# A change to a kernel

A Trainium2 kernel in raw Bass. Each change is traced through the code before it is run; then its result is given, and at the end why.

## The inputs

From the reference program:

~~~python
D_MODEL = 1024
BATCH = 1
SEQ = 256
DEPTH = 2
N_EVEN = (DEPTH + 1) // 2
N_ODD = DEPTH // 2
A_WIDTH = D_MODEL // 2
A_GROUP = 128
A_GROUPS = A_WIDTH // A_GROUP
A_CHUNK = 128
LN_EPS = 1e-5
B_WIDTH = D_MODEL // 2
B_HEAD = 64
B_HEADS = B_WIDTH // B_HEAD
LORA_W = 64
LORA_A = 64
LORA_G = 128
GN_EPS = 64e-5
SHIFT_W = 3 * B_WIDTH + LORA_W + LORA_A + LORA_G
EVEN_IN = 2 * A_WIDTH + SHIFT_W
C_HEAD = 64
C_HEADS = D_MODEL // C_HEAD
C_PATTERNS = ((128, 1), (512, 4), (2048, 16))
Q_BLOCK = 128
NEG_INF = -1e30
D_FF = 2816
CONV_WIDTH = 3
RMS_EPS = 1e-6
N_EVEN_2 = (DEPTH + 1) // 2
N_ODD_2 = DEPTH // 2
N_SUB = 3
FFN_RES = 0.5
D_FF_2 = ((8 * D_MODEL // 3 + 127) // 128) * 128
POOL_WINDOWS = (2, 4, 8, 16)
POOL_GROUPS = len(POOL_WINDOWS)
POOL_DIM = D_MODEL // 2
POOL_GROUP_DIM = POOL_DIM // POOL_GROUPS
D_SSM = D_MODEL
SSD_HEADDIM = 64
SSD_HEADS = D_SSM // SSD_HEADDIM
SSD_GROUPS = 2
D_STATE = 128
CONV_K = 4
CONV_DIM = D_SSM + 2 * SSD_GROUPS * D_STATE
def setup_inputs(seed=0):
    out = dict(first_inputs(seed))
    for name, value in second_inputs(seed + 1).items():
        if name != "x":
            out[name + "_2"] = value
    for name, value in third_inputs(seed + 2).items():
        if name != "x":
            out[name + "_3"] = value
    return out
def setup_inputs(seed=0):
    import zlib
    import numpy as np
    out = dict(_drawn_inputs(seed))
    spreads = {}
    factors = {'ev_ln_g': 5.213,
     'ev_ln_b': 4.75,
     'ev_b_s': 3.521,
     'ev_w2': 6.523,
     'ev_a0': 2.914,
     'ev_k_k': 8.0,
     'ev_k_a': 6.025,
     'ev_gn_g': 6.441,
     'ev_gn_b': 5.47,
     'od_norm': 8.0,
     'pool_scale_2': 5.388,
     'ssd_conv_b_2': 6.823,
     'ssd_d_2': 6.97,
     'ssd_norm_g_2': 3.486,
     'mla_q_norm_g_2': 8.0,
     'mla_kv_norm_g_2': 7.605,
     'gla_out_norm_3': 3.205,
     'conv_b_3': 4.033}
    for name, (base, spread) in spreads.items():
        noise = np.random.default_rng([zlib.crc32(name.encode()), seed]).standard_normal(out[name].shape)
        drawn = base * np.exp(spread * noise) if base else spread * noise
        out[name] = jnp.asarray(drawn.astype(out[name].dtype))
    for name, factor in factors.items():
        out[name] = (out[name] * factor).astype(out[name].dtype)
    return out
~~~

## The kernel

This version passes the check below. Parts that the changes do not touch are left out, as marked.

~~~python
from contextlib import ExitStack
import numpy as np
import concourse.bass as bass
from concourse import mybir
F32 = mybir.dt.float32
F32R = mybir.dt.float32r
I32 = mybir.dt.int32
ALU = mybir.AluOpType
ACT = mybir.ActivationFunctionType
P = 128
T = 256
NCH = T // P
D = 1024
KD = D // P
DFF = 2816
KF = DFF // P
TILES = 16
UNIT = TILES * P
SLOTS = 3
HALF_E = float(np.exp(-0.5))
STREAM = [
# ... lines 22 to 29 left out
UNITS = 0
# ... lines 31 to 99 left out
class Steps:
# ... lines 101 to 107 left out
    def at(self, name):
        return self.known[name] if self.known is not None else 1
def three_blocks(nc, dram, out, counts):
    S = Steps(counts)
    stack = ExitStack()
    with stack:
        def sb(name, shape, dt=F32):
            return stack.enter_context(nc.sbuf_tensor(name, shape, dt))
        def sem(name):
            return stack.enter_context(nc.semaphore(name))
        ring = sb("ring", [P, SLOTS, UNIT])
        w_hi = sb("w_hi", [P, SLOTS, UNIT], F32R)
        w_lo = sb("w_lo", [P, SLOTS, UNIT], F32R)
        x = sb("x", [P, KD, T])
        h_hi = sb("h_hi", [P, KD, T], F32R)
# ... lines 123 to 129 stand in the diff
        const = sb("const", [P, NCONST])
        mod = sb("mod", [P, 144])
        modg = sb("modg", [P, 48])
        modr = sb("modr", [P, 48])
        mixed_size = 21504
        with ExitStack() as over:
            g_hi = over.enter_context(nc.sbuf_tensor("g_hi", [P, KF, T], F32R))
            g_lo = over.enter_context(nc.sbuf_tensor("g_lo", [P, KF, T], F32R))
            zs = over.enter_context(nc.sbuf_tensor("zs", [P, 2, 2, T], F32))
            acc = over.enter_context(nc.sbuf_tensor("acc", [P, 2, 2, T], F32))
            sil = over.enter_context(nc.sbuf_tensor("sil", [P, 2, T], F32))
            gf = over.enter_context(nc.sbuf_tensor("gf", [P, 2, T], F32))
        with ExitStack() as over:
            over.enter_context(nc.sbuf_tensor("below", [P, mixed_size - 8 * T], F32))
            e_hi = over.enter_context(nc.sbuf_tensor("e_hi", [P, 4, T], F32R))
            e_lo = over.enter_context(nc.sbuf_tensor("e_lo", [P, 4, T], F32R))
        mix = sb("mix", [P, mixed_size])
        ps = [stack.enter_context(nc.psum_tensor(f"ps{i}", [P, 512], F32)) for i in range(8)]
        w_full = [sem(f"w_full{i}") for i in range(SLOTS)]
        hi_ready, unit_done = sem("hi_ready"), sem("unit_done")
        lo_ready = [sem(f"lo_ready{i}") for i in range(SLOTS)]
# ... lines 151 to 159 left out
        def after(name):
            return steps[name.split(":")[0]], S.at(name)
        def step(name):
            S.mark(name)
            return steps[name.split(":")[0]], 1
# ... lines 165 to 182 left out
        ones, ident, blk64, tri = C("ones"), C("ident"), C("blk64"), C("tri", 256)
        eps_at = {e: const[:, CCOL["eps"] + j:CCOL["eps"] + j + 1] for e, j in EPS_COL.items()}
        order = [n for n, _, _ in STREAM]
# ... lines 186 to 189 left out
        for name in order:
# ... lines 191 to 193 left out
        def hi(act, n, i=0):
            if not isinstance(i, int) or n < UNITS:
# ... lines 196 to 198 left out
                act.activation(w_hi[:, n % SLOTS], ring[:, n % SLOTS], ACT.Copy).then_inc(hi_ready, 1)
        def lo(dve, n, i=0):
            if not isinstance(i, int) or n < UNITS:
# ... lines 202 to 207 stand in the diff
            return pe.matmul(o, w[1], a_hi, start=False, stop=last, **kw)
        def a_unit(pe, n, bank, i=0, blocks=2, ks=KD, parts=None):
# ... lines 210 to 228 stand in the diff
                for k in range(ks):
                    c = (2 * k + b) * P
                    done = product(pe, ps[bank][:, b * T:(b + 1) * T], (w_hi[:, s, c:c + P], w_lo[:, s, c:c + P]),
                                   h_hi[:, k], h_lo[:, k], k == 0, k == ks - 1)
            done.then_inc(unit_done, 1)
        def a_unit_by_token(pe, n, bank):
            pe.wait_ge(lo_ready[n % SLOTS], n // SLOTS + 1)
            s = n % SLOTS
            for c in range(NCH):
                o = ps[bank][:, c * T:(c + 1) * T]
                for k in range(KD):
                    t = slice(c * P, (c + 1) * P)
                    wh, wl = w_hi[:, s, k * T:(k + 1) * T], w_lo[:, s, k * T:(k + 1) * T]
# ... lines 242 to 245 left out
        def b_unit(pe, n, i, a_hi, a_lo, first, last, tag=None):
            pe.wait_ge(lo_ready[n % SLOTS], n // SLOTS + 1 + i)
# ... lines 248 to 251 left out
            for kk, b in tiles:
                c = (8 * kk + b) * P
                done = product(pe, ps[2 + b // 2][:, (b % 2) * T:(b % 2 + 1) * T],
                               (w_hi[:, s, c:c + P], w_lo[:, s, c:c + P]), a_hi(kk), a_lo(kk),
                               first and kk == 0 and b % 2 == 0, last and kk == 1 and b % 2 == 1,
                               skip_group_check=True)
# ... lines 258 to 260 left out
        def norm_act(act, tag, src, kb, size, eps, ready, shift=None, dst=0, split=True, between=None):
            norm_act_squares(act, tag, src, kb, eps, ready, dst)
            if between:
                between()
            norm_act_root(act, tag, size, eps)
            if split:
                norm_act_parts(act, tag, kb, shift, dst)
        def norm_act_squares(act, tag, src, kb, eps, ready, dst=0):
            act.activation(root[:, 2:3], eps_at[eps], ACT.Sqrt)
            for q in range(kb // 2):
                for w in ready(q):
                    act.wait_ge(*w)
                act.activation(hf[:, dst + 2 * q:dst + 2 * q + 2], src[:, 2 * q:2 * q + 2],
# ... lines 274 to 280 stand in the diff
                act.wait_ge(*after(f"dve:{tag}.h{k}"))
                src, dest = hf[:, dst + k], h_hi[:, dst + k]
                done = act.activation(dest, src, ACT.Copy) if shift is None else \
                    act.activation(dest, src, ACT.Identity, bias=shift(k))
                done.then_inc(*step(f"act:{tag}.hi{k}"))
# ... lines 286 to 317 stand in the diff
                                         scalar=gain(k), in1=rstd_over, op0=ALU.mult,
                                         op1=ALU.mult).then_inc(*step(f"dve:{tag}.h{k}"))
            for q in range(kb // 2 if split else 0):
                dve.wait_ge(*after(f"act:{tag}.hi{2 * q + 1}"))
                k = dst + 2 * q
                if shift is None:
                    done = dve.tensor_tensor(h_lo[:, k:k + 2], hf[:, k:k + 2], h_hi[:, k:k + 2], ALU.subtract)
                else:
                    for j in range(2):
# ... lines 327 to 334 stand in the diff
                                             x[:, 2 * q:2 * q + 2], ALU.add)
                else:
                    for b in range(2):
                        done = dve.scalar_tensor_tensor(out=x[:, 2 * q + b], in0=ps[2 + q][:, b * T:(b + 1) * T],
# ... lines 339 to 344 stand in the diff
                    pe.wait_ge(*after(waits[l]))
                far = 2 * l >= KD
                end = l == count[name] - 1
# ... lines 348 to 353 stand in the diff
        def b_stage_dve(dve, name, owed=0):
            for l in range(count[name] - owed):
                lo(dve, BASE[name] + l + SLOTS)
        def groups(eng, name, first, number, body):
# ... lines 358 to 361 left out
            turns = (number - peel) // 3
            if turns > 1:
                with eng.Fori(0, turns, 1) as i:
                    for j in range(3):
                        body(b + first + peel + j, i)
                peel += 3 * turns
            for l in range(first + peel, first + number):
                body(b + l, 0)
        def a_stage_pe(pe, name, parts, ch, by_token=0, half_last=False, ks=KD, before={}):
# ... lines 371 to 412 left out
        MODS = {"ffn0": 0, "ffn1": 1, "ffn2": 2, "ffn3": 3}
        FFN_TURNS = 9
# ... lines 415 to 417 left out
        def mod_dve(dve, f, j, i):
            dve.wait_ge(m_full[j], 16 * (FFN_TURNS * f + 1) + i * 16)
            for b in range(2):
                done = dve.tensor_tensor_reduce(out=m_ring[:, j, b], in0=m_ring[:, j, b], in1=m_cs, scale=1.0, scalar=0.0,
                                                op0=ALU.mult, op1=ALU.add, accum_out=m_sum[:, 2 * j + b:2 * j + b + 1])
            done.then_inc(m_done, 1)
            if j == 1:
                dve.wait_ge(m_done, 2 * FFN_TURNS * f + 2 + i * 2)
                dve.tensor_tensor(mod[:, bass.ds(36 * f + i * 4, 4)], m_sum[:],
                                  vec[:, bass.ds(VCOL["mod_b_2"] + 36 * f + i * 4, 4)], ALU.add).then_inc(m_part, 1)
                dve.wait_ge(m_part, FFN_TURNS * f + 1 + i)
# ... lines 429 to 435 left out
            dve.wait_ge(*after(f"dve:mod{l}"))
        def ffn_order(eng, name, up, down):
# ... lines 438 to 444 stand in the diff
                up(2 * j, b + 3 * j - 1, 0), up(2 * j + 1, b + 3 * j, 0), down(j - 1, b + 3 * j + 1, 0)
            down(10, b + 32, 0)
        def ffn_pe(pe, name, parts):
            f = int(name[3:])
            conv = name in conv_ffns
            def up(m, n, i):
# ... lines 451 to 455 left out
                a_unit(pe, n, m % 2, i, parts=parts if m == 0 else None)
# ... lines 457 to 462 left out
        def ffn_act(act, name):
            f = int(name[3:])
            conv = name in conv_ffns
            def up(m, n, i):
                e = m % 2
                act.wait_ge(unit_done, n + 1 + i * 3)
                if conv:
# ... lines 470 to 473 left out
                    for half in range(2):
                        done = act.activation(acc[:, e, half], ps[e][:, half * T:(half + 1) * T], ACT.Identity,
                                              scale=vat("fcw" + name[3:], 88 + 22 * half + m + i * 2),
# ... lines 477 to 487 left out
                dst = g_hi[:, m] if isinstance(i, int) else g_hi[:, m + 2 * i]
                act.activation(dst, gf[:, e], ACT.Copy).then_inc(ghi_done, 1)
# ... lines 490 to 498 left out
        def ffn_dve(dve, name):
            f = int(name[3:])
            conv = name in conv_ffns
            def up(m, n, i):
                e = m % 2
                if conv:
# ... lines 505 to 507 left out
                    for half in range(2):
                        dve.scalar_tensor_tensor(out=acc[:, e, half, 1:T], in0=zs[:, e, half, 0:T - 1],
                                                 scalar=vat("fcw" + name[3:], 44 + 22 * half + m + i * 2),
                                                 in1=acc[:, e, half, 1:T], op0=ALU.mult,
                                                 op1=ALU.add).then_inc(taps_done, 1)
                    for half in range(2):
                        dve.wait_ge(taps_done, k + half + 1 + i * 8)
                        dve.scalar_tensor_tensor(out=acc[:, e, half, 2:T], in0=zs[:, e, half, 0:T - 2],
                                                 scalar=vat("fcw" + name[3:], 22 * half + m + i * 2),
                                                 in1=acc[:, e, half, 2:T], op0=ALU.mult,
                                                 op1=ALU.add).then_inc(taps_done, 1)
                if m % 2 == 0:
                    lo(dve, n + SLOTS, i)
                dve.wait_ge(silu_done, 22 * f + m + 1 + i * 2)
                if 22 * f + m >= 2:
                    dve.wait_ge(glo_done, 22 * f + m - 1 + i * 2)
                if conv:
# ... lines 525 to 534 stand in the diff
                if j == 10 and name in ("ffn1", "ffn3"):
                    mod_gains(dve, MODS[name] // 2)
            ffn_order(dve, name, up, down)
        def ffn_pool(pool, name):
            f = int(name[3:])
            def up(m, n, i):
                pool.wait_ge(ghi_done, 22 * f + m + 1 + i * 2)
# ... lines 542 to 547 stand in the diff
        EB, EW = 5632, 9216
        ev_raw = carve(0, 22, T)
        ORDER = (12, 13, 4, 5, 6, 7, 0, 1, 2, 3, 8, 9, 10, 11)
# ... lines 551 to 794 left out
        def head_over(pe, tag, first):
# ... lines 796 to 801 left out
            done.then_inc(*step(f"pe:{tag}over"))
# ... lines 803 to 819 left out
        def ev_act_early(act):
            raw, pm = ev_raw, ev_pm
            for l in range(EV_UNITS):
# ... lines 823 to 826 left out
                if 3 <= l < 10:
                    act.wait_ge(z_free, zbase["ev_in"] + l)
                    for b in ORDER[2 * l - 6:2 * l - 4]:
                        act.activation(pm[:, b], raw[:, raw_of[b]], ACT.Copy, scale=omu[:, b:b + 1]).then_inc(*step(f"act:ev.p{b}"))
# ... lines 831 to 841 left out
                if l == 6:
                    act.wait_ge(*after("dve:ev.kk0"))
                    act.wait_ge(unit_done, BASE["ev_in"] + 1)
                    act.activation(hf[:, 0:4], ev_kk, ACT.Square).then_inc(*step("act:ev.kksq"))
# ... lines 846 to 853 left out
                if l == 8:
                    act.wait_ge(*after("dve:ev.kkm"))
                    act.activation(hroot[:, 0], hroot[:, 0], ACT.Sqrt).then_inc(*step("act:ev.kkr"))
                    act.wait_ge(*after("pe:ev.cum"))
                    act.wait_ge(*after("dve:ev.p9"))
                    for b in range(4):
                        done = act.activation(ev_e1[:, b].rearrange("p c e t -> p (c e t)"), ps[3 + b][:], ACT.Exp,
                                              scale=-HALF_E)
# ... lines 862 to 865 left out
                if l == 10:
                    act.wait_ge(*after("pe:ev.f"))
                    act.activation(ev_f, ps[7][:, 0:4], ACT.Exp, scale=-HALF_E).then_inc(*step("act:ev.f"))
# ... lines 869 to 872 left out
        def ev_act(act):
# ... lines 874 to 902 left out
            act.activation(hf[:, 0:4], ev_oc, ACT.Square).then_inc(*step("act:ev.osq"))
# ... lines 904 to 910 left out
        def ev_dve_early(dve):
            raw, pm = ev_raw, ev_pm
            for l in range(EV_UNITS):
# ... lines 914 to 923 left out
                if l == 5:
# ... lines 925 to 929 left out
                    dve.reciprocal(rstd[:], rms[:]).then_inc(*step("dve:ev.lrstd"))
                    dve.wait_ge(*after("dve:ev.lrstd"))
                    dve.tensor_tensor(ev_xc, ev_xc, by_block(rstd[:], 4), ALU.mult).then_inc(*step("dve:ev.v1"))
# ... lines 933 to 937 left out
                if l == 7:
# ... lines 939 to 943 left out
                    dve.tensor_tensor(pm[:, 4:8], pm[:, 4:8], hf[:, 4:8], ALU.mult).then_inc(*step("dve:ev.k"))
                if l == 8:
# ... lines 946 to 954 left out
                    dve.reciprocal(hroot[:, 1], hroot[:, 0]).then_inc(*step("dve:ev.krs"))
# ... lines 956 to 968 left out
        def ev_dve(dve):
# ... lines 970 to 988 left out
            dve.tensor_tensor(h_lo[:, 0:4], ev_ya, h_hi[:, 0:4], ALU.subtract).then_inc(*step("dve:ev.yalo"))
            for m in range(16):
# ... lines 991 to 996 left out
                dve.tensor_tensor(ev_m4[m // 8][:, m % 8].rearrange("p (f e) t -> p f e t", f=2),
                                  bank(6 + m % 2, 2, 2, P), tri2.unsqueeze(1).broadcast_to([P, 2, 2, P]), ALU.mult).then_inc(*step(f"dve:ev.m4_{m}"))
# ... lines 999 to 1045 left out
            dve.reciprocal(hroot[:, 1], hroot[:, 0]).then_inc(*step("dve:ev.ors"))
# ... lines 1047 to 1059 left out
            for j in range(2):
                dve.wait_ge(*after(f"act:ev.ybhi{j}"))
                dve.tensor_tensor(h_lo[:, 4 + 2 * j:6 + 2 * j], ev_yb[:, 2 * j:2 * j + 2], h_hi[:, 4 + 2 * j:6 + 2 * j],
                                  ALU.subtract).then_inc(*step(f"dve:ev.yblo{j}"))
# ... lines 1064 to 1071 left out
        norm_of = {
# ... lines 1073 to 1088 left out
        last_unit = dict(ffn_last)
        for a, b in (("ev", "ev_out"), ("dil", "od_out"), ("ssd", "ab_out"), ("mla", "mla_o"), ("gla", "mix_out")):
            if b in BASE:
                last_unit[a] = BASE[b] + count[b] - 1
# ... lines 1093 to 1100 left out
        def ev_all_pe(pe):
            ev_pe_early(pe)
            ev_pe(pe)
            b_stage_pe(pe, "ev_out", ["dve:ev.yalo", None, "dve:ev.yblo0", "dve:ev.yblo1"], "ev")
        def ev_all_act(act):
            ev_act_early(act)
            ev_act(act)
            b_stage_act(act, "ev_out", owed=1)
# ... lines 1109 to 1115 stand in the diff
            return ps[i % 4][:, 0:P], ps[i % 4][:, P:3 * P]
        def att_pe(pe, a):
# ... lines 1118 to 1120 left out
            for k in range(n + 3):
                if k < n:
# ... lines 1123 to 1127 left out
                    for j in range(last + 1):
                        for c in range(NCH):
                            for e, h in enumerate(pair):
                                q, key = terms[e][j]
                                done = pe.matmul(scores_of(h)[c], q[:, c * P:(c + 1) * P], key[:, 0:(c + 1) * P],
                                                 start=j == 0 and c == 0, stop=j == last, skip_group_check=True)
                    done.then_inc(*step(f"pe:{t}.s{k}"))
                m = k - 3
                if m >= 0:
                    pe.wait_ge(*after(f"act:{t}.pt{m}"))
                    if m % 2 == 0 and m >= 4:
                        pe.wait_ge(*after(f"dve:{t}.lo{m // 2 - 2}"))
# ... lines 1140 to 1159 left out
        def att_act(act, a):
            t, n = a["tag"], a["heads"] // 2
            for k in range(1, n + 4):
# ... lines 1163 to 1180 left out
                if m >= 0 and m % 2 == 1:
                    j = m // 2
                    act.wait_ge(*after(f"pe:{t}.o{m}"))
                    act.activation(h_hi[:, 2 * j:2 * j + 2], bank(6 + j % 2, 2, T), ACT.Copy).then_inc(*step(f"act:{t}.hi{j}"))
        def att_dve(dve, a):
            t, n = a["tag"], a["heads"] // 2
            for k in range(n + 3):
                if k < n:
# ... lines 1189 to 1191 left out
                    for h in (2 * k, 2 * k + 1):
                        for c in range(NCH):
                            done = dve.tensor_tensor_reduce(out=att_rows(a, h, c), in0=scores_of(h)[c], in1=a["bias"](h, c),
                                                            scale=1.0, scalar=-3e38, op0=ALU.add, op1=ALU.max,
# ... lines 1196 to 1201 left out
                if 0 <= m < n:
                    pair = slice(2 * m, 2 * m + 2)
                    dve.wait_ge(*after(f"act:{t}.e{m}"))
                    dve.reciprocal(a["st"][:, 3, pair], a["st"][:, 2, pair]).then_inc(*step(f"dve:{t}.r{m}"))
# ... lines 1206 to 1212 left out
                if m >= 0 and m % 2 == 1:
                    j = m // 2
                    dve.wait_ge(*after(f"act:{t}.hi{j}"))
                    dve.tensor_tensor(h_lo[:, 2 * j:2 * j + 2], bank(6 + j % 2, 2, T), h_hi[:, 2 * j:2 * j + 2],
                                      ALU.subtract).then_inc(*step(f"dve:{t}.lo{j}"))
# ... lines 1218 to 1227 left out
        dil = {
            "tag": "dil.att", "heads": 16, "scale": 0.125,
# ... lines 1230 to 1234 left out
        def dil_pe(pe):
# ... lines 1236 to 1238 left out
            b_stage_pe(pe, "od_out", att_parts(dil), "dil")
        def dil_act(act):
# ... lines 1241 to 1243 left out
            b_stage_act(act, "od_out", owed=1)
        def dil_dve(dve):
# ... lines 1246 to 1252 stand in the diff
        ml_k = carve(5632, 8, T)
        ml_v = carve(7680, NCH, D)
# ... lines 1255 to 1260 left out
        mla = {
            "tag": "mla.att", "heads": 16, "scale": float(1 / np.sqrt(96)),
# ... lines 1263 to 1269 left out
        def mla_pe(pe):
            for l in range(5):
                if l >= 3:
                    pe.wait_ge(z_free, zbase["mla_in"] + l - 2)
# ... lines 1274 to 1282 stand in the diff
                src = ml_in[:, 8] if j == 4 else ml_q[:, 8 + j]
                done = pe.matmul(bank(2 + j // 2, 2, T)[:, j % 2], ml_rot, src, start=True, stop=True)
            done.then_inc(*step("pe:mla.rot"))
            for w in ("act:mla.kv.hi1", "dve:mla.kv.lo0"):
                pe.wait_ge(*after(w))
            n = BASE["ukv"]
            pe.wait_ge(lo_ready[n % SLOTS], n // SLOTS + 1)
            for c in range(NCH):
                for half in range(2):
                    o = ps[6 * c + half][:]
                    for kk in range(2):
                        t = slice(c * P, (c + 1) * P)
                        e = kk * D + half * 512
                        wh, wl = w_hi[:, n % SLOTS, e:e + 512], w_lo[:, n % SLOTS, e:e + 512]
# ... lines 1297 to 1304 left out
        def mla_act(act):
# ... lines 1306 to 1319 left out
            act.wait_ge(*after("dve:mla.q.rstd"))
# ... lines 1321 to 1325 left out
            act.activation(ml_cos, ml_ang, ACT.Sin, scale=0.5).then_inc(*step("act:mla.sin"))
            act.wait_ge(unit_done, BASE["ukv"] + 1)
            for c in range(NCH):
                for half in range(2):
                    done = act.activation(ml_v[:, c, 512 * half:512 * half + 512], ps[6 * c + half][:], ACT.Copy)
# ... lines 1331 to 1335 left out
            for j in range(2):
                hi(act, BASE["ukv"] + j + SLOTS)
            att_act(act, mla)
            b_stage_act(act, "mla_o", owed=1)
        def mla_dve(dve):
            for l in range(3):
                lo(dve, BASE["mla_in"] + l + SLOTS)
            norm_dve_root(dve, "mla.q")
# ... lines 1344 to 1350 stand in the diff
            dve.wait_ge(*after("dve:mla.pos"))
            dve.tensor_scalar(ml_ang, ml_turn, ml_invf, None, ALU.mult).then_inc(*step("dve:mla.a0"))
# ... lines 1353 to 1355 left out
            dve.tensor_scalar(ml_turn, ml_turn, MAGIC, None, ALU.subtract).then_inc(*step("dve:mla.t1"))
# ... lines 1357 to 1363 left out
            norm_dve_parts(dve, "mla.kv", ml_in[:, 6:8], 2, lambda k: V("mla_kv_norm_g_2", k), dst=6)
# ... lines 1365 to 1378 left out
            dve.tensor_tensor(ml_q[:, 8:12], ml_q[:, 8:12], ml_t[:, 0:4], ALU.add)
            dve.tensor_tensor(ml_in[:, 8], ml_in[:, 8], ml_t[:, 4], ALU.add).then_inc(*step("dve:mla.rope"))
# ... lines 1381 to 1387 stand in the diff
        sd_cb = carve(6400, 12, T)
        sd_const = carve(9472, 3072)
# ... lines 1390 to 1408 left out
        def ssd_pool(pool):
# ... lines 1410 to 1424 left out
            pool.tensor_tensor(sd_pd, sd_pd, sd_u, ALU.subtract).then_inc(*step("pool:ssd.d"))
# ... lines 1426 to 1508 left out
        def ssd_act(act):
# ... lines 1510 to 1559 left out
            for j in range(4):
                act.wait_ge(*after(f"dve:ssd.yz{j}"))
                act.activation(hf[:, 2 * j:2 * j + 2], sd_y[:, 2 * j:2 * j + 2], ACT.Square).then_inc(*step(f"act:ssd.gsq{j}"))
# ... lines 1563 to 1570 left out
        def ssd_dve(dve):
# ... lines 1572 to 1640 left out
            for g in range(4):
                done = dve.scalar_tensor_tensor(out=h_lo[:, g], in0=bank(6 + g // 2, 2, T)[:, g % 2],
                                                scalar=V("pool_scale_2", g), in1=h_hi[:, g], op0=ALU.mult,
                                                op1=ALU.subtract)
            done.then_inc(*step("dve:ssd.plo"))
            dve.wait_ge(*after("act:ssd.grms"))
            dve.reciprocal(hroot[:, 1, 0:4], hroot[:, 0, 0:4]).then_inc(*step("dve:ssd.rs"))
            dve.wait_ge(*after("pe:ssd.gover"))
            for b in range(8):
                done = dve.scalar_tensor_tensor(out=hf[:, b], in0=sd_y[:, b], scalar=V("ssd_norm_g_2", b),
# ... lines 1651 to 1653 left out
            for j in range(4):
                dve.wait_ge(*after(f"act:ssd.yhi{j}"))
# ... lines 1656 to 1662 stand in the diff
        gl_q, gl_k, gl_r, gl_ga, gl_gb = (gl_proj[:, a:b] for a, b in ((0, 4), (4, 8), (8, 16), (16, 24), (24, 32)))
        gl_qb, gl_kb, gl_lr = gl_proj[:, 32:36], gl_proj[:, 36:40], gl_proj[0:16, 40]
# ... lines 1665 to 1685 left out
        def gla_pool(pool):
            pool.wait_ge(*after("act:gla.biasrow"))
            pool.dma_start(skew, gl_biasrow[0:8].unsqueeze(1).broadcast_to([8, P, 384])).then_inc(load_sem("skew"), 16)
# ... lines 1689 to 1691 left out
        def gla_pe(pe):
# ... lines 1693 to 1700 left out
            def sums():
# ... lines 1702 to 1758 left out
        def gla_act(act):
# ... lines 1760 to 1763 left out
            act.dma_start(gl_rel[32:33], dram["const"][0:1, CCOL["ones"]:CCOL["ones"] + 8]).then_inc(s, 16)
# ... lines 1765 to 1767 left out
            def forget():
# ... lines 1769 to 1773 left out
                act.activation(gl_tmp, gl_tmp, ACT.Exp, scale=-1.0).then_inc(*step("act:gla.exp"))
# ... lines 1775 to 1777 left out
                act.activation(gl_biasrow[0:8], ps[7][0:8, 0:384], ACT.Copy, scale=8.0).then_inc(*step("act:gla.biasrow"))
            def decays():
# ... lines 1780 to 1783 left out
                act.activation(gl_f, ps[4][:, 0:4], ACT.Exp, scale=-1 / 16).then_inc(*step("act:gla.e"))
# ... lines 1785 to 1795 left out
            for h in range(4):
                act.wait_ge(*after(f"pe:gla.o{h}"))
                act.activation(hf[:, 2 * h:2 * h + 2], bank(2 + h, 2, T), ACT.Square).then_inc(*step(f"act:gla.gsq{h}"))
# ... lines 1799 to 1815 left out
        def gla_dve(dve):
# ... lines 1817 to 1837 left out
            for b in range(8):
                if b % 2 == 0:
                    dve.wait_ge(*after(f"act:gla.gsq{b // 2}"))
                if b == 4:
                    dve.wait_ge(*after("act:gla.grms"))
                    dve.reciprocal(hroot[:, 1, 0:8], hroot[:, 0, 0:8]).then_inc(*step("dve:gla.grs"))
# ... lines 1844 to 1854 left out
            for h in range(4):
                s = slice(2 * h, 2 * h + 2)
                dve.wait_ge(*after(f"act:gla.ghi{h}"))
                dve.tensor_tensor(h_lo[:, s], gl_r[:, s], h_hi[:, s], ALU.subtract).then_inc(*step(f"dve:gla.glo{h}"))
# ... lines 1859 to 1864 left out
            lo(dve, BASE["br_gla"] + 3 + SLOTS)
            dve.wait_ge(load_sem("bias"), 16)
            att_dve(dve, moba)
            b_stage_dve(dve, "br_moba", owed=1)
            for q in range(4):
                s = slice(2 * q, 2 * q + 2)
# ... lines 1871 to 1874 left out
            for q in range(4):
                s = slice(2 * q, 2 * q + 2)
                dve.wait_ge(*after(f"act:gla.mhi{q}"))
# ... lines 1878 to 1884 stand in the diff
            @block.sync
            def _(sp):
# ... lines 1887 to 1889 left out
                for n in range(SLOTS):
                    sp.dma_start(ring[:, n], dram["weights"][n]).then_inc(w_full[n], 16)
                def units(n, end):
                    turns = (end - n) // 3
                    with sp.Fori(0, turns, 1) as i:
                        for j in range(3):
                            sp.wait_ge(lo_ready[(n + j) % SLOTS], (n + j) // SLOTS + i)
                            sp.dma_start(ring[:, (n + j) % SLOTS], dram["weights"][n + j + i * 3]).then_inc(
                                w_full[(n + j) % SLOTS], 16)
                    for m in range(n + 3 * turns, end):
                        sp.wait_ge(lo_ready[m % SLOTS], m // SLOTS)
                        sp.dma_start(ring[:, m % SLOTS], dram["weights"][m]).then_inc(w_full[m % SLOTS], 16)
                def mod_unit(f, j, i=0):
                    sp.dma_start(m_ring[:, j].rearrange("p b k -> p (b k)"),
                                 dram["modw"][2 * FFN_TURNS * f + j + i * 2]).then_inc(m_full[j], 16)
                at = SLOTS
                for s, f in MODS.items():
# ... lines 1907 to 1913 left out
                    for j in range(2):
                        if f:
                            sp.wait_ge(m_done, 2 * FFN_TURNS * f)
                        mod_unit(f, j)
                    with sp.Fori(0, FFN_TURNS - 1, 1) as i:
                        for j in range(3):
                            n = b + 11 + j
                            sp.wait_ge(lo_ready[n % SLOTS], n // SLOTS + i)
                            sp.dma_start(ring[:, n % SLOTS], dram["weights"][n + i * 3]).then_inc(w_full[n % SLOTS], 16)
                            if j < 2:
                                sp.wait_ge(m_done, 2 * FFN_TURNS * f + j + 1 + i * 2)
# ... lines 1925 to 1946 left out
            def _(act):
                act.wait_ge(const_in, 16)
                owed = None
                for i, s in enumerate(STAGES):
# ... lines 1951 to 1954 left out
                    owed = None if s.startswith("fin") else last_unit[s] + SLOTS
# ... lines 1956 to 1962 left out
            def _(dve):
# ... lines 1964 to 1967 left out
                owed = None
                lo(dve, 0)
                for i, s in enumerate(STAGES):
                    norm_dve(dve, s, x, KD, norm_of[s][0], shift=norm_of[s][1], split=not s.startswith("fin"),
                             to=x if s.startswith("fin") and s != "fin3" else None)
                    for n in ([1, 2] if i == 0 else [owed] if owed else []):
                        lo(dve, n)
                    owed = None if s.startswith("fin") else last_unit[s] + SLOTS
                    if s.startswith("ffn"):
                        ffn_dve(dve, s)
# ... lines 1978 to 1984 stand in the diff
                for s in STAGES:
                    if s.startswith("ffn"):
                        ffn_pool(pool, s)
                    elif s in mixers["pool"]:
# ... lines 1989 to 1992 left out
def a_units(w):
# ... lines 1994 to 1996 left out
    return full.reshape(KD, P, n // 256, 256).transpose(2, 1, 0, 3).reshape(n // 256, P, UNIT)
def b_units(w):
    return w.reshape(-1, 2, P, D).transpose(0, 2, 1, 3).reshape(-1, P, UNIT)
# ... lines 2000 to 2010 left out
def lay_out(a):
# ... lines 2012 to 2041 left out
    def gla_in():
        w = a["w_in_3"][0]
        c = np.cumsum([0, 512, 512, 1024, 1024, 16, 512, 512, 512, 2048])
        qa, ka, va, ra, lr, qb, kb, vb, gates = (w[:, c[j]:c[j + 1]] for j in range(9))
# ... lines 2046 to 2113 left out
~~~

## The check

Each version is built for the chip and then run in the instruction-level simulator with its race detector on. The run must end, and the outputs must be finite and agree with the reference within bounds. A version can fail by a data race, a semaphore race, a deadlock, NaN or inf, wrong values, a read of memory that it has not written, or a refusal by the build. The simulator fills memory that was never written with NaN and refuses most reads of bytes that still belong to an earlier tile.

## Change 1, to the kernel above

~~~diff
--- before.py
+++ after.py
@@ -123,7 +123,6 @@
         h_lo = sb("h_lo", [P, KD, T], F32R)
         hf = sb("hf", [P, KD, T])
         root = sb("root", [P, 3])
-        rtok = sb("rtok", [P, 2])
         rms = sb("rms", [P, T])
         rstd = sb("rstd", [P, T])
         vec = sb("vec", [P, NVEC])
@@ -202,6 +201,14 @@
                 dve.wait_ge(hi_ready, n + 1 + i * 3)
                 dve.tensor_tensor(w_lo[:, n % SLOTS], ring[:, n % SLOTS], w_hi[:, n % SLOTS],
                                   ALU.subtract).then_inc(lo_ready[n % SLOTS], 1)
+        def lo_half(dve, n, half):
+            cols = slice(half * UNIT // 2, (half + 1) * UNIT // 2)
+            if half == 0:
+                dve.wait_ge(hi_ready, n + 1)
+            done = dve.tensor_tensor(w_lo[:, n % SLOTS, cols], ring[:, n % SLOTS, cols], w_hi[:, n % SLOTS, cols],
+                                     ALU.subtract)
+            if half == 1:
+                done.then_inc(lo_ready[n % SLOTS], 1)
         def product(pe, o, w, a_hi, a_lo, first, last, **kw):
             pe.matmul(o, w[0], a_hi, start=first, stop=False, **kw)
             pe.matmul(o, w[0], a_lo, start=False, stop=False, **kw)
@@ -210,19 +217,18 @@
             pe.wait_ge(lo_ready[n % SLOTS], n // SLOTS + 1 + i)
             s = n % SLOTS
             if parts:
-                for b in range(2):
-                    for k in range(ks):
+                for k in range(ks):
+                    pe.wait_ge(*after(f"act:{parts}.hi{k}"))
+                    for b in range(2):
                         c, o = (2 * k + b) * P, ps[bank][:, b * T:(b + 1) * T]
-                        if b == 0:
-                            pe.wait_ge(*after(f"act:{parts}.hi{k}"))
                         pe.matmul(o, w_hi[:, s, c:c + P], h_hi[:, k], start=b == 0 and k == 0, stop=False,
                                   skip_group_check=True)
                         pe.matmul(o, w_lo[:, s, c:c + P], h_hi[:, k], start=False, stop=False, skip_group_check=True)
-                for b in range(2):
-                    for k in range(ks):
+                for k in range(ks):
+                    if k % 2 == 0:
+                        pe.wait_ge(*after(f"dve:{parts}.lo{k // 2}"))
+                    for b in range(2):
                         c, o = (2 * k + b) * P, ps[bank][:, b * T:(b + 1) * T]
-                        if b == 0 and k % 2 == 0:
-                            pe.wait_ge(*after(f"dve:{parts}.lo{k // 2}"))
                         done = pe.matmul(o, w_hi[:, s, c:c + P], h_lo[:, k], start=False, stop=b == 1 and k == ks - 1,
                                          skip_group_check=True)
             for b in range(0 if parts else blocks):
@@ -274,7 +280,7 @@
                                ACT.Square).then_inc(*step(f"act:{tag}.sq{q}"))
         def norm_act_root(act, tag, size, eps):
             act.wait_ge(*after(f"pe:{tag}.ss"))
-            act.activation(root[:, 0:2], ps[norm_banks(tag)[0]][:, 0:2], ACT.Sqrt, scale=1.0 / size,
+            act.activation(rms[:], ps[norm_banks(tag)[0]][:, 0:T], ACT.Sqrt, scale=1.0 / size,
                            bias=eps_at[eps]).then_inc(*step(f"act:{tag}.rms"))
         def norm_act_parts(act, tag, kb, shift=None, dst=0):
             for k in range(kb):
@@ -286,32 +292,20 @@
         def norm_banks(tag):
             return (3, 5) if tag == "mla.kv" else (6, 7)
         def norm_pe(pe, tag, kb, dst=0):
-            norm_pe_sums(pe, tag, kb, dst)
-            norm_pe_over(pe, tag)
-        def norm_pe_sums(pe, tag, kb, dst=0):
-            sums = norm_banks(tag)[0]
+            sums = ps[norm_banks(tag)[0]][:, 0:T]
             for k in range(kb):
                 if k % 2 == 0:
                     pe.wait_ge(*after(f"act:{tag}.sq{k // 2}"))
-                for c in range(NCH):
-                    done = pe.matmul(ps[sums][:, c:c + 1], hf[:, dst + k, c * P:(c + 1) * P], ones[:, 0:1],
-                                     start=k == 0 and c == 0, stop=k == kb - 1 and c == 1, skip_group_check=True)
+                done = pe.matmul(sums, ones, hf[:, dst + k], start=k == 0, stop=k == kb - 1)
             done.then_inc(*step(f"pe:{tag}.ss"))
-        def norm_pe_over(pe, tag):
-            over = norm_banks(tag)[1]
-            pe.wait_ge(*after(f"dve:{tag}.rstd"))
-            for c in range(NCH):
-                done = pe.matmul(ps[over][:, c * P:(c + 1) * P], rtok[:, c:c + 1].broadcast_to([P, P]), ident,
-                                 start=True, stop=True)
-            done.then_inc(*step(f"pe:{tag}.over"))
         def norm_dve(dve, tag, src, kb, gain, shift=None, dst=0, split=True, to=None):
             norm_dve_root(dve, tag)
             norm_dve_parts(dve, tag, src, kb, gain, shift, dst, split, to)
         def norm_dve_root(dve, tag):
             dve.wait_ge(*after(f"act:{tag}.rms"))
-            dve.reciprocal(rtok[:], root[:, 0:2]).then_inc(*step(f"dve:{tag}.rstd"))
+            dve.reciprocal(ps[norm_banks(tag)[1]][:, 0:T], rms[:]).then_inc(*step(f"dve:{tag}.rstd"))
         def norm_dve_parts(dve, tag, src, kb, gain, shift=None, dst=0, split=True, to=None):
-            dve.wait_ge(*after(f"pe:{tag}.over"))
+            dve.wait_ge(*after(f"dve:{tag}.rstd"))
             rstd_over = ps[norm_banks(tag)[1]][:, 0:T]
             for k in range(kb):
                 dve.scalar_tensor_tensor(out=hf[:, dst + k] if to is None else to[:, k], in0=src[:, k],
@@ -327,8 +321,10 @@
                         done = dve.scalar_tensor_tensor(out=h_lo[:, k + j], in0=hf[:, k + j], scalar=shift(k + j),
                                                         in1=h_hi[:, k + j], op0=ALU.add, op1=ALU.subtract)
                 done.then_inc(*step(f"dve:{tag}.lo{q}"))
-        def residual_dve(dve, tag, last_unit, factor=None):
+        def residual_dve(dve, tag, last_unit, factor=None, between=None):
             for q in range(4):
+                if q == 1 and between is not None:
+                    lo_half(dve, between, 0)
                 dve.wait_ge(*(after(f"pe:{tag}.b{q}") if q < 3 else (unit_done, last_unit + 1)))
                 if factor is None:
                     done = dve.tensor_tensor(x[:, 2 * q:2 * q + 2], ps[2 + q][:].rearrange("p (a b) -> p a b", a=2),
@@ -339,6 +335,8 @@
                                                         scalar=factor(2 * q + b), in1=x[:, 2 * q + b],
                                                         op0=ALU.mult, op1=ALU.add)
                 done.then_inc(*step(f"dve:{tag}.res{q}"))
+            if between is not None:
+                lo_half(dve, between, 1)
         def b_stage_pe(pe, name, waits, tag, shift=0):
             for l in range(count[name]):
                 if waits[l]:
@@ -348,6 +346,9 @@
                 b_unit(pe, BASE[name] + l, 0, lambda kk: e_hi[:, 2 * l + kk - KD] if far else h_hi[:, (2 * l + kk + shift) % KD],
                        lambda kk: e_lo[:, 2 * l + kk - KD] if far else h_lo[:, (2 * l + kk + shift) % KD],
                        l == 0, end, tag if end else None)
+        def between_of(s):
+            n = last_unit[s] + (1 if s.startswith("ffn") else 2)
+            return n if n < UNITS else None
         def b_stage_act(act, name, owed=0):
             for l in range(count[name] - owed):
                 hi(act, BASE[name] + l + SLOTS)
@@ -438,7 +439,7 @@
             b = BASE[name]
             up(0, b, 0), up(1, b + 1, 0)
             up(2, b + 2, 0), up(3, b + 3, 0), down(0, b + 4, 0)
-            turns = FFN_TURNS - (name == order[-1])
+            turns = FFN_TURNS - 1
             with eng.Fori(0, turns, 1) as i:
                 up(4, b + 5, i), up(5, b + 6, i), down(1, b + 7, i)
             for j in range(turns + 2, 11):
@@ -525,10 +526,12 @@
                     dve.wait_ge(taps_done, k + 4 + i * 8)
                 val = acc[:, e, 1] if conv else ps[e][:, T:2 * T]
                 dve.tensor_tensor(gf[:, e], val, sil[:, e], ALU.mult).then_inc(g_done, 1)
-                if m % 2 == 1:
+                if m % 2 == 1 and m < KF - 1:
                     lo(dve, n + SLOTS, i)
                 if name in MODS and not isinstance(i, int):
                     mod_dve(dve, MODS[name], m - 4, i)
+                elif name in MODS and m >= KF - 2:
+                    mod_dve(dve, MODS[name], m - KF + 2, FFN_TURNS - 1)
             def down(j, n, i):
                 if j == 0 and name in ("ffn0", "ffn3"):
                     dve.wait_ge(*after(f"act:{name}.c"))
@@ -542,6 +545,8 @@
                 dst, src = (g_lo[:, m], g_hi[:, m]) if isinstance(i, int) else (g_lo[:, m + 2 * i], g_hi[:, m + 2 * i])
                 pool.tensor_tensor(dst, gf[:, m % 2], src, ALU.subtract).then_inc(glo_done, 1)
             def down(j, n, i):
+                if j == 9 and n + SLOTS < UNITS:
+                    pool.wait_ge(lo_ready[(n + 2) % SLOTS], (n + 2) // SLOTS + 1)
                 if j < 10:
                     lo(pool, n + SLOTS, i)
             ffn_order(pool, name, up, down)
@@ -1109,7 +1114,7 @@
         def ev_all_dve(dve):
             ev_dve_early(dve)
             ev_dve(dve)
-            b_stage_dve(dve, "ev_out", owed=1)
+            b_stage_dve(dve, "ev_out", owed=2)
         mixers["pe"]["ev"], mixers["act"]["ev"], mixers["dve"]["ev"], mixers["pool"]["ev"] = \
             ev_all_pe, ev_all_act, ev_all_dve, ev_pool
         def scores_of(i):
@@ -1246,7 +1251,7 @@
             a_stage_dve(dve, "qkv")
             dve.wait_ge(load_sem("dil"), 16)
             att_dve(dve, dil)
-            b_stage_dve(dve, "od_out", owed=1)
+            b_stage_dve(dve, "od_out", owed=2)
         mixers["pe"]["dil"], mixers["act"]["dil"], mixers["dve"]["dil"] = dil_pe, dil_act, dil_dve
         ml_in = carve(0, 10, T)
         ml_q = carve(2560, 12, T)
@@ -1274,9 +1279,9 @@
                 if l == 4:
                     norm_pe(pe, "mla.q", 6)
                 a_unit(pe, BASE["mla_in"] + l, l % 3, 0, blocks=2 if l < 4 else 1, parts="mla" if l == 0 else None)
-            norm_pe_sums(pe, "mla.kv", 2, dst=6)
+            norm_pe(pe, "mla.kv", 2, dst=6)
             a_stage_pe(pe, "uq", "mla.q", 6, ks=6)
-            norm_pe_over(pe, "mla.kv")
+            pe.wait_ge(*after("dve:mla.kv.rstd"))
             pe.wait_ge(z_free, zbase["uq"] + 6)
             pe.wait_ge(load_sem("mla"), 32)
             for j in range(5):
@@ -1344,7 +1349,6 @@
             lo(dve, BASE["mla_in"] + 3 + SLOTS)
             norm_dve_parts(dve, "mla.q", ml_in, 6, lambda k: V("mla_q_norm_g_2", k))
             lo(dve, BASE["mla_in"] + 4 + SLOTS)
-            dve.wait_ge(*after("pe:mla.q.over"))
             norm_dve_root(dve, "mla.kv")
             dve.wait_ge(load_sem("mla"), 32)
             dve.tensor_copy(ml_turn, ml_pos.bitcast(I32)).then_inc(*step("dve:mla.pos"))
@@ -1381,7 +1385,7 @@
             att_dve(dve, mla)
             for j in range(2):
                 lo(dve, BASE["ukv"] + j + SLOTS)
-            b_stage_dve(dve, "mla_o", owed=1)
+            b_stage_dve(dve, "mla_o", owed=2)
         mixers["pe"]["mla"], mixers["act"]["mla"], mixers["dve"]["mla"] = mla_pe, mla_act, mla_dve
         sd_raw, sd_u, sd_z = carve(0, 12, T), carve(3072, 4, T), carve(4096, 8, T)
         sd_dt = carve(6144, T)
@@ -1656,7 +1660,7 @@
                 hi_, lo_ = (h_hi[:, 4 + 2 * j:6 + 2 * j], h_lo[:, 4 + 2 * j:6 + 2 * j]) if j < 2 else \
                     (e_hi[:, 2 * j - 4:2 * j - 2], e_lo[:, 2 * j - 4:2 * j - 2])
                 dve.tensor_tensor(lo_, hf[:, 2 * j:2 * j + 2], hi_, ALU.subtract).then_inc(*step(f"dve:ssd.ylo{j}"))
-            b_stage_dve(dve, "ab_out", owed=1)
+            b_stage_dve(dve, "ab_out", owed=2)
         mixers["pe"]["ssd"], mixers["act"]["ssd"], mixers["dve"]["ssd"], mixers["pool"]["ssd"] = \
             ssd_pe, ssd_act, ssd_dve, ssd_pool
         gl_proj = carve(0, 41, T)
@@ -1878,7 +1882,7 @@
                 p = (2 * q + 4) % KD
                 dve.tensor_tensor(h_lo[:, p:p + 2], gl_mixed[:, s], h_hi[:, p:p + 2], ALU.subtract).then_inc(*step(f"dve:gla.mlo{q}"))
             lo(dve, BASE["br_moba"] + 1 + SLOTS)
-            b_stage_dve(dve, "mix_out", owed=1)
+            b_stage_dve(dve, "mix_out", owed=2)
         mixers["pe"]["gla"], mixers["act"]["gla"], mixers["dve"]["gla"], mixers["pool"]["gla"] = \
             gla_pe, gla_act, gla_dve, gla_pool
         with nc.Block() as block:
@@ -1978,7 +1982,7 @@
                     elif s in mixers["dve"]:
                         mixers["dve"][s](dve)
                     if not s.startswith("fin"):
-                        residual_dve(dve, s, last_unit[s], norm_of[s][2])
+                        residual_dve(dve, s, last_unit[s], norm_of[s][2], between_of(s))
             @block.gpsimd
             def _(pool):
                 pool.wait_ge(const_in, 16)
~~~

### Trace

1. Hunks in order.
   - `rtok` (8 bytes per partition) is dropped.
   - `lo_half` is added: half of `w_lo[:, n % SLOTS]`, `hi_ready`, `lo_ready[n % SLOTS]`.
   - `a_unit` with `parts`: the k loop goes outside the b loop.
   - Norm: the root goes to `rms[:]` from 256 columns; `norm_pe` uses `ones` as stationary and `hf` as moving operand; `norm_pe_over` and its `over` step disappear; the reciprocal now writes PSUM bank 7 (bank 5 for `mla.kv`).
   - `residual_dve` gets `between`; `between_of` is added.
   - `ffn_order` always takes 8 turns; the odd `lo` at m = 21 is dropped; `mod_dve` is peeled; Pool gets a wait at j == 9.
   - Five `b_stage_dve` calls get `owed=2`; mla loses one wait and gains another; the block call passes `between_of(s)`.

2. `a_unit` with `parts`. The order is now k=0 b=0, k=0 b=1, and so on. The only `start` is `b == 0 and k == 0`, the first matmul in the bank. Does b=1 at k=0 add to stale data? The PSUM page of the Trainium skill says a first matmul clears the bits of the whole 2 KiB bank on its quadrants, so the b=1 columns overwrite. Columns T to 2T never meet a second start. The waits `hi{k}` and `lo{k // 2}` precede both blocks. The last issued is b=1, k=ks-1, and `done.then_inc(unit_done, 1)` takes that one. With ks=6, the `lo` waits run 0, 1, 2. Closed.

3. Norm arithmetic. `pe.matmul(sums, ones, hf[:, dst + k], ...)`: `ones` is stationary, giving [128, 256] with every row the sum over partitions. It is one chain per bank with start at k=0 and stop at kb-1. 256 fp32 columns fit one bank, and both operands are fp32 as before. The width of `C("ones")` is in a line left out; `C("tri", 256)` naming its width and the other three omitting it points to a default of 128. Activation then writes sqrt(sum/size + eps) into `rms`, [128, 256], and the reciprocal is already the broadcast form that `rstd_over` reads. The values agree with the old route.

4. Is the reciprocal into PSUM legal? VectorE, SBUF input, fp32 output: the PSUM page allows 4-byte writes. Its later reader takes `in1=rstd_over` as the only PSUM input. VectorE writes and then reads the bank; the skill warns that the drain does not protect a same-engine read. `dve.wait_ge(*after(f"dve:{tag}.rstd"))` stands between them.

5. Does anything else hold bank 7 when VectorE writes it? The write follows `act:{tag}.rms`, which follows `pe:{tag}.ss`. TensorE matmuls complete in program order, so every earlier PE write to bank 7 is finished. Attention's ScalarE read of bank 6 + j%2 is followed by a VectorE wait on `act:{t}.hi{j}`. The previous norm's reads of bank 7 are VectorE's own and feed the `h` steps that later stages wait for.

6. The removed `over` step also took PE's wait on `dve:{tag}.rstd` with it, which had held PE until ScalarE finished reading bank 6. Can PE now write bank 6 early? In a stage's first unit PE waits for `act:{parts}.hi0`, which waits for `dve:{tag}.h0`, behind rstd and rms. After a `fin` norm, the next norm's matmuls wait for `act:...sq0`, behind that rms on the ScalarE queue. After `mla.q`, PE runs unit 4 in bank 4 % 3 = 1, then the `mla.kv` sums in bank 3; neither is bank 6. Closed for the printed places.

7. `mla.kv`: sums in bank 3, over in bank 5. `uq` waits for the `mla.q` parts and its z rotation is the other three banks by the printed pattern; `a_stage_pe`'s body is left out. The rotation matmuls at j = 2, 3 write `bank(3)`, where ScalarE read sums; the new `pe.wait_ge(*after("dve:mla.kv.rstd"))` comes first, and rstd follows rms. Bank 5 is last read by the earlier residual on VectorE. `ukv`'s first unit writes `ps[6 * c + half]`: 0, 1, 6, 7, and PE waits for `act:mla.kv.hi1` before it, so bank 5 stays intact for the kv parts.

8. `rms` is shared by `mla.q` and `mla.kv`. Could ScalarE overwrite it before VectorE's reciprocal has read it? `act.wait_ge(*after("dve:mla.q.rstd"))` stands in `mla_act`. The kv root lies in neighbouring lines left out; the wait's only printed purpose is to precede it. The deleted VectorE wait on `pe:mla.q.over` guarded `rtok`, which no longer exists. The `ev` layer norm also reads `rms`; its writer comes many waits after the stage norm's rstd.

9. `between` indices. For an ffn with base b the last unit is b+32, so `last_unit[s] + 1` = b+33. Formerly `lo(dve, n + SLOTS)` at m = 21, n = b+30, produced b+33; that call is now blocked by `m < KF - 1`. Pool's j=9 gives b+34, and `owed` gives b+35: each unit once. For a mixer with last unit L, `owed=2` leaves L+2 and L+3; `between_of` gives L+2 and `owed` gives L+3. Each once. `between_of` returns None beyond `UNITS`, matching the guard in `lo`.

10. `lo_half` ordering. Half 0 waits for `hi_ready` at n+1; half 1 follows on the strict FIFO of VectorE, and the increment sits on half 1. Halves cover columns 0:1024 and 1024:2048. The old consumer of `w_lo` is PE on unit n-3; line 196 onward of `hi` is left out, but `lo` itself relies on the same single `hi_ready` wait, and `lo_half` keeps it.

11. `ffn_order`: turns = 8, so the loop covers m = 4..19 and n = b+5..b+28. The peel is j = 10 only: up(20, b+29), up(21, b+30), down(9, b+31), then down(10, b+32). Loop-time m is 4 or 5, so `m < KF - 1` never blocks a loop trip. Loop-time j is 1, so Pool's test hits only the peel.

12. Modulation. Loop trips give i = 0..7 with j 0, 1; the peel gives `m - KF + 2` = 0, 1 with i = 8. Its waits are `m_full[j]` at 16(9f+1)+128 and, for j=1, `m_done` at 18f+18 and `m_part` at 9f+9. The sync queue issues one `mod_unit` up front and loops `FFN_TURNS - 1` = 8 times, so nine loads each. `bass.ds(36 * f + 32, 4)` ends at 36f+36. Complete before `mod_gains` at j == 10.

13. Can the delays form a cycle? Pool at j=9, n = b+31, waits for `lo_ready[(b+33) % 3]` at (b+33)//3 + 1, which half 1 in the residual reaches. Pool's `glo_done` for m=21 was issued earlier, so down 10 on PE is not held. VectorE's half 0 needs `hi` of b+33, which needs its load; sync waits for `lo` of b+30, done in the loop's last trip at up(5) (n = b+27), so the load can go. Sync's load of b+36 waits for b+33, which no one in the residual needs. PE's next units come after the norm, hence after the residual; b+34 is then freed by Pool. For mixers, L+2's load waits for `lo` of L-1, long done. No cycle found.

14. Weighing up. No printed line breaks. The riskiest new access is VectorE's reciprocal into bank 7 or 5, closed by the wait on `act:{tag}.rms` behind `pe:{tag}.ss`, and for bank 3 by the new wait on `dve:mla.kv.rstd`. What remains is a use of the removed names in unseen lines. The forecast is a pass.

Verdict before the run: it passes the check (chance of passing: 86 in 100).

### Result

The version passed the check. It also gave the right result on a Trainium2 chip.

## Why change 1 passed

A near version failed with a data race:

~~~text
RaceCondition: Single-core race (core 0)
READ(ring) without proper synchronization with prior op WRITE(ring) that updates w_full0 to 288, but this READ only waited on w_full0 >= 272. The prior op is SDMA packets on HWDGE queue of SP (qSPDynamicHW) engines 0,1,2,3,4,5,6,7,8,9,10,11,12,13,14,15 (#73 on engine 0).
Prior Instruction I-225 :  SP DMACopy out=[dt.float32@ring_set:[[6144, 128], [1, 2048]], R64[SP_bcreg0_lo:SP_bcreg0_hi]] in=[dt.float32@in_weights_set:R[SP_tmp_223][[2048, 128], [1, 2048]], R64[SP_bcreg0_lo:SP_bcreg0_hi]] queue=qSPDynamicHW mode=Copy oob_is_err=True cce_op=AluOpType.bypass single_packet=False ant_dge_precooked=True  update:S[w_full0]+=16
[cut]
~~~

From that version to this one:

~~~diff
--- before.py
+++ after.py
@@ -440,5 +440,5 @@
             up(0, b, 0), up(1, b + 1, 0)
             up(2, b + 2, 0), up(3, b + 3, 0), down(0, b + 4, 0)
-            turns = FFN_TURNS - (name == order[-1])
+            turns = FFN_TURNS - 1
             with eng.Fori(0, turns, 1) as i:
                 up(4, b + 5, i), up(5, b + 6, i), down(1, b + 7, i)
@@ -531,4 +531,6 @@
                 if name in MODS and not isinstance(i, int):
                     mod_dve(dve, MODS[name], m - 4, i)
+                elif name in MODS and m >= KF - 2:
+                    mod_dve(dve, MODS[name], m - KF + 2, FFN_TURNS - 1)
             def down(j, n, i):
                 if j == 0 and name in ("ffn0", "ffn3"):
~~~

The easiest place to break was the unit after an ffn, b+33. `between_of` names it as `last_unit[s] + 1`, and `residual_dve` builds its `w_lo` through `lo_half`, so no earlier line may build it too.

`turns = FFN_TURNS - 1` keeps it single. The loop traces m = 4 and 5 for 8 trips and reaches m = 19. m = 20 and 21 are then peeled as plain numbers, so `if m % 2 == 1 and m < KF - 1` can skip the call at m = 21, n = b+30.

The near version made 9 trips for every ffn but the last. Up 21 then ran as traced m = 5, the guard stayed true, and `lo(dve, n + SLOTS, i)` built b+33 and incremented `lo_ready`. By the code, that count lets SP load b+36 into the slot, while `lo_half` has yet to read `ring` for b+33.

The message fits: a READ of `ring` that waited for `w_full0 >= 272`, load 17 (unit 48), against an SP write to 288, load 18 (unit 51), three units apart. It does not name the reader; `lo_half` is likely. The near version's 9 trips also left Pool's `j == 9` wait unreached. The peeled `mod_dve` call supplies the ninth modulation turn that the shorter loop drops.

The trace in hindsight. The forecast was right. Steps 9 and 11 decided it: b+33 is built once, because the 8-trip loop ends at m = 19 and m = 21 is a plain number. Step 13 adds that the load of b+36 waits for b+33, though the trace never says that a second build would release that load early. 

Steps 3, 7 and 8 rested partly on left-out lines: the default width of `C`, the body of `a_stage_pe` and the neighbouring lines of `mla_act`. Step 12's reload inside the sync loop is also left out. The simulator pass settles these for the simulator, as well as the doubt about removed names; the reported right result on the chip is separate evidence.

To carry over. When a unit's build moves out of a loop under a guard on a Python index, run the last trip and check that the index there is the real one and not the traced first-trip value; a second build also counts up the semaphore that frees the slot.
